# A change to a kernel

A Trainium2 kernel in Tile. Each change is traced through the code before it is run; then its result is given, and at the end why.

## The inputs

From the reference program:

~~~python
D_MODEL = 1024
BATCH = 1
SEQ = 256
DEPTH = 1
MLSTM_HEADS = 4
MLSTM_HEAD_DIM = 256
MLSTM_WIDTH = MLSTM_HEADS * MLSTM_HEAD_DIM
MLSTM_CONV = 4
MLSTM_CHUNK = 64
MOBA_HEADS = 8
MOBA_HEAD_DIM = 128
MOBA_WIDTH = MOBA_HEADS * MOBA_HEAD_DIM
MOBA_BLOCK = 256
MOBA_TOPK = 3
MOBA_Q_CHUNK = 32
NUM_BUCKETS = 32
REL_MAX_DISTANCE = 128
D_FF = 2816
FFN_CONV = 3
ALPHA = (2 * DEPTH) ** 0.25
BETA = (8 * DEPTH) ** -0.25
LN_EPS = 1e-5
SPLIT_SIZES = (MLSTM_WIDTH, MLSTM_WIDTH, MLSTM_WIDTH, MLSTM_WIDTH,
               MLSTM_HEADS, MLSTM_HEADS,
               MOBA_WIDTH, MOBA_WIDTH, MOBA_WIDTH,
               D_MODEL, D_MODEL)
N_IN = 4 * MLSTM_WIDTH + 2 * MLSTM_HEADS + 3 * MOBA_WIDTH + 2 * D_MODEL
MLSTM_V_START = 2 * MLSTM_WIDTH
MLSTM_F_START = 4 * MLSTM_WIDTH + MLSTM_HEADS
MOBA_V_START = 4 * MLSTM_WIDTH + 2 * MLSTM_HEADS + 2 * MOBA_WIDTH
kernel_name = "hybrid_mlstm_moba_convffn_deepnorm"
~~~

The reference program's inputs, by name, type and shape:

~~~text
x: float32 [1, 256, 1024]
w_in: float32 [1, 1024, 9224]
b_in: float32 [1, 9224]
conv_qk: float32 [1, 4, 2048]
mlstm_norm: float32 [1, 1024]
rel_bias: float32 [32, 8]
w_branch_a: float32 [1, 1024, 1024]
w_branch_b: float32 [1, 1024, 1024]
w_out: float32 [1, 1024, 1024]
ln1_g: float32 [1, 1024]
ln1_b: float32 [1, 1024]
w_up: float32 [1, 1024, 5632]
conv_ffn: float32 [1, 3, 5632]
w_down: float32 [1, 2816, 1024]
ln2_g: float32 [1, 1024]
ln2_b: float32 [1, 1024]
~~~

## The kernel

This version passes the check below. Parts that the changes do not touch are left out, as marked.

~~~python
import math
from contextlib import ExitStack
import numpy as np
import concourse.bass as bass
import concourse.tile as tile
from concourse import mybir
from concourse._compat import with_exitstack
F32 = mybir.dt.float32
F32R = mybir.dt.float32r
BF16 = mybir.dt.bfloat16
AF = mybir.ActivationFunctionType
ALU = mybir.AluOpType
PSUM = bass.MemoryType.PSUM
DRAM = bass.MemoryType.DRAM
P = 128
S = 256
D = 1024
KT = D // P
NG = 4
# ... lines 20 to 34 left out
def chunk_order():
    order = [("o", c) for c in range(4)]
    for g in range(NG):
# ... lines 38 to 45 left out
    assert sum(k == "up" for k, _ in order) == NF and sum(k == "dn" for k, _ in order) == NF // 2
# ... lines 47 to 55 left out
class Kernel:
    def __init__(self, ctx, tc, wst, wif, xt, x, vec, rows, bif, rel, ident, onehot, out):
# ... lines 58 to 63 left out
        self.evac, self.side_pe, self.side_elem, self.mixed = {}, {}, {}, {}
    def load(self, s):
        if s >= len(self.order):
            return
        t = self.stream.tile([P, 2048], F32, tag="raw", name=f"raw{s}", bufs=3)
        for c in (slice(0, 1024), slice(1024, 2048)) if s < 9 else (slice(0, 2048),):
            self.nc.sync.dma_start(t[:, c], self.wst[s, :, c])
        self.raw[s] = t
    def split_into(self, wh, wl, raw):
        self.nc.scalar.copy(wh, raw)
        self.nc.vector.tensor_sub(wl, raw, wh.bitcast(F32))
# ... lines 75 to 77 left out
    def split_parts(self, s):
# ... lines 79 to 84 left out
        else:
            wh = self.stream.tile([P, WCOLS], F32R, tag="wh", name=f"wh{s}", bufs=3)
            wl = self.stream.tile([P, WCOLS], F32R, tag="wl", name=f"wl{s}", bufs=3)
            a = shift(*self.order[s])
        e, z, n, _ = odd(*self.order[s])
# ... lines 90 to 97 left out
        return [lambda c=c: self.split_into(*c) for c in cuts]
    def row_sums(self, n):
        s, raw = self.summed[n]
        for k in range(2):
            self.nc.scalar.activation(self.st[0]["r"], raw[:, k * D:(k + 1) * D], AF.Copy,
                                      accum_out=self.sums[:, n, k, 0:1])
    def split_sums(self, n):
        s, _ = self.summed.pop(n)
        a = self.col(s, D)
        wh, wl = (bass.AP(t.tensor, t.offset + D, [list(t.ap[0]), [a, 2], [1, 2]]) for t in self.w[s])
        self.split_into(wh, wl, self.sums[:, n])
    def col(self, s, c):
        e, z, n, _ = odd(*self.order[s])
        return c + (e if c >= 256 else 0) + (z if c >= 2048 - n else 0)
    def mm3(self, ps, ah, al, bh, bl, start, stop, first=None, only=(0, 1, 2)):
# ... lines 113 to 116 left out
    def mm_feat(self, s, ps, xh, xl, mid=None):
        wh, wl = self.w.pop(s)
        _, _, n, first = odd(*self.order[s])
        ks = list(range(KT))
        for i, j in enumerate((1, 0) if first and n == P else (0, 1)):
# ... lines 122 to 128 left out
    def mm_tok(self, s, ps, xh, xl, toks=(0, 1), kouter=False, ks=range(KT), first=None, only=(0, 1, 2),
               ends=(0, KT - 1)):
        todo = [(k, t) for k in ks for t in toks] if kouter else [(k, t) for t in toks for k in ks]
        for k, t in todo:
            c = slice(t * P, (t + 1) * P)
# ... lines 134 to 137 left out
    def ps_main(self, name):
        return self.psum.tile([P, 2, 256], F32, tag="mm", name=name, bufs=3)
    def ps_side(self, shape, name):
        return self.psum.tile(shape, F32, tag="sd", name=name, bufs=5)
    def run(self):
        tc, nc, ctx = self.tc, self.nc, self.ctx
        const = ctx.enter_context(tc.tile_pool(name="const", bufs=1))
        self.stream = ctx.enter_context(tc.tile_pool(name="stream", bufs=3))
        self.psum = ctx.enter_context(tc.tile_pool(name="psum", bufs=1, space=PSUM))
        dram = ctx.enter_context(tc.tile_pool(name="dram", bufs=1, space=DRAM))
        self.const = const
        ctx.enter_context(tc.manual_schedule())
        y_cm = tc.tile_pool(name="y", bufs=1, side="right")
        yp = y_cm.__enter__()
        mix_cm = tc.tile_pool(name="mix", bufs=1)
        mp = mix_cm.__enter__()
        self.yp, self.mp = yp, mp
        pre_cm = tc.tile_pool(name="pre", bufs=1)
# ... lines 156 to 176 left out
        yah, yal = (yp.tile([P, KT * S + 64], F32R, name=n) for n in ("yah", "yal"))
        self.yah, self.yal = (t[:, 0:KT * S].rearrange("p (k s) -> p k s", k=KT) for t in (yah, yal))
# ... lines 179 to 182 left out
        raw = [self.stream.tile([P, 2048], F32, tag="raw", name=f"raw{s}", bufs=3) for s in range(2)]
        raw += [self.sg["gb"].rearrange("p k s -> p (k s)"), sigo.rearrange("p k s -> p (k s)")]
        whl = [tuple(self.stream.tile([P, WCOLS], F32R, tag=n, name=f"{n}{s}", bufs=3) for n in ("wh", "wl"))
               for s in (0, 2, 3)]
        whl.insert(1, tuple(t[:, 24:24 + KT * S] for t in (yah, yal)))
# ... lines 188 to 190 left out
        cut = [(k // 4, slice(k % 4 * 512, k % 4 * 512 + 512)) for k in range(KT)]
        pieces = {0: 1, 1: 1, 2: 1, 3: 1, 4: 2, 6: 2}
        for k, (s, c) in enumerate(cut):
            dma(xraw[:, k], self.xt_d[:, k])
            for t in (2, 3, s) if k < 2 else (2, s, 3):
                if t == s:
                    dma(raw[s][:, c], self.wst[s, :, c])
                elif k in pieces:
                    d = slice(k * 256, (k + pieces[k]) * 256)
                    dma(raw[t][:, d], self.wst[t, :, d])
                if t == 3 and k == 0:
                    nc.gpsimd.dma_start(self.wif, self.wif_d)
            if k == 3:
                dma(brow.rearrange("p (a d) -> p a d", a=2), self.rows_d[0:2, :].unsqueeze(0))
                dma(bif, self.bif_d.to_broadcast([P, 8]))
        nc.gpsimd.partition_broadcast(bo, brow[:, 0:D])
        nc.gpsimd.partition_broadcast(self.bvm, brow[:, D:2 * D])
        twice = (2, NB)
        small = [(vec, self.vec_d), (ident, self.ident_d)]
        for t, d in ((rel, self.rel_d.unsqueeze(0).to_broadcast([*twice, 8])),
                     (onehot, self.onehot_d[:, 0:S].unsqueeze(0).to_broadcast([*twice, S]))):
            small.append((t, d))
        v3 = [t.rearrange("p (k f) -> p k f", k=KT) for t in whl[3]]
        for k, (s, c) in enumerate(cut):
            self.split_into(xth[:, k], xtl[:, k], xraw[:, k])
            if k == 0:
                nc.gpsimd.tensor_copy(self.xfirst, xth[:, 0, 0:P])
            n = pieces.get(k, 0)
            d = slice(k * 256, (k + n) * 256)
            if n:
                self.split_into(whl[2][0][:, d], whl[2][1][:, d], raw[2][:, d])
            if k >= 2:
                self.split_into(whl[s][0][:, c], whl[s][1][:, c], raw[s][:, c])
            if k == 0:
                self.split_into(v3[0][:, :, 256:264], v3[1][:, :, 256:264], self.wif)
            if n:
                self.split_into(*(t[:, k:k + n, 0:256] for t in v3),
                                raw[3][:, d].rearrange("p (k f) -> p k f", k=n))
            if k < 2:
                self.split_into(whl[s][0][:, c], whl[s][1][:, c], raw[s][:, c])
        both = xp.tile([2 * NB, 8], F32R, name="relhl")
        oneh = self.ybl.rearrange("p k s -> p (k s)")[0:2 * NB, 0:S]
        def rel_split():
            nc.scalar.copy(both, rel)
            nc.scalar.copy(oneh, onehot)
            nc.vector.tensor_sub(both[NB:], rel[NB:], both[NB:].bitcast(F32))
        self.step_o(whl, bo)
        for s in range(4, 9):
            if s == 7:
                self.split(4)
            self.load(s)
            if s < 6:
                for _ in range(2):
                    dma(*small.pop(0))
        g = nc.gpsimd
        self.hl = {n: (mp.tile([P, 2, S], F32R, name=n + "h"), mp.tile([P, 2, S], F32R, name=n + "l"))
                   for n in ("qm", "km", "kb")}
        self.qb = [mp.tile([P, 2, P], d, name=f"qb{n}") for n, d in (("h", F32R), ("l", F32R), ("f", F32))]
        self.kbf = mp.tile([P, 2, P], F32, name="kbf")
        self.vb = [mp.tile([P, S], d, name=f"vb{n}") for n, d in (("h", F32R), ("l", F32R), ("f", F32))]
        self.vmh = mp.tile([P, 2, 258], F32R, name="vmh")
        self.vml = mp.tile([P, 2, 258], F32R, name="vml")
        for j in range(2):
            g.memset(self.vmh[:, j, 256:258].bitcast(F32), 1.0)
            g.memset(self.vml[:, j, 256:258].bitcast(F32), 0.0)
        self.cbuf = mp.tile([P, 2, S + 3], F32, name="cbuf")
        for j in range(2):
            g.memset(self.cbuf[:, j, 0:3], 0.0)
        self.nM = mp.tile([P, S], F32, name="nM")
        self.nMb = mp.tile([P, S], F32, name="nMb")
        self.toe = mp.tile([P, 2, S], F32, name="toe")
        self.cv = {n: mp.tile([P, 2, S], F32, name="cv" + n) for n in ("qm", "km")}
        self.ones4 = xp.tile([4, 2 * S], F32, name="ones4")
        g.memset(self.ones4[:, 0:S], 1.0)
        g.memset(self.ones4[:, S:2 * S], 0.0)
        self.mhalf = const.tile([P, 2], F32, name="mhalf")
        for j in range(2):
            g.memset(self.mhalf[:, j:j + 1], -0.5)
        N = len(self.order)
        self.start_g = {}
        for s, (kind, i) in enumerate(self.order):
            if kind == "qm":
                self.start_g[i] = s
        self.pst = {}
        self.rel_bias_expand(both, oneh, rel_split)
        self.gates_schedule(bif)
        for gi in range(NG):
# ... lines 278 to 283 stand in the diff
        ffn_cm = tc.tile_pool(name="ffn", bufs=1)
        ahead_cm = tc.tile_pool(name="ahead", bufs=1, side="right")
        first = {k: self.order.index((k, 0)) for k in ("wa", "wo", "up")}
        for f in [self.gate_sums] + self.o_sums:
            f()
        self.split(5)
        for s, (kind, i) in list(enumerate(self.order))[4:]:
            if s == 10:
                pre_cm.__exit__(None, None, None)
                self.open_att(att_cm.__enter__())
            if s == first["wa"]:
                self.elem_work(s)
                att_cm.__exit__(None, None, None)
                mix_cm.__exit__(None, None, None)
                self.open_post(post_cm.__enter__())
                mg = mg_cm.__enter__()
                self.mgh = mg.tile([P, KT, S], F32R, name="mgh")
                self.mgl = mg.tile([P, KT, S], F32R, name="mgl")
            if s == first["wo"]:
                self.elem_work(s)
                y_cm.__exit__(None, None, None)
                zp = ahead_cm.__enter__()
                for j in range(2):
                    self.extra[first["up"] + j] = tuple(
                        zp.tile([P, 2112], F32R, name=f"ahead{n}{j}") for n in "hl")
            if s == first["up"]:
                self.elem_work(s)
                mg_cm.__exit__(None, None, None)
                self.fp = ffn_cm.__enter__()
                self.fp.tile([P, 24], F32, name="gap")
            late = s == first["up"]
            self.elem_work(s, [] if late else self.split_parts(s + 2))
            self.load(s + 5)
            if s in (first["wo"], first["wo"] + 1):
                self.split(s + 4)
            getattr(self, "step_" + kind)(s, i)
            for f in self.side_pe.pop(s, []):
                f()
            if late:
                self.split(s + 2)
        self.finish()
        ahead_cm.__exit__(None, None, None)
        ffn_cm.__exit__(None, None, None)
        post_cm.__exit__(None, None, None)
    def elem_work(self, s, split=()):
        work = self.evac.pop(s - 1, [])
        work = (list(work) if isinstance(work, (list, tuple)) else [work]) + self.side_elem.pop(s, [])
        work = self.mixed.pop(s, lambda w: w)(work)
        split = list(split)
        for f in work:
            if f is not None:
                f()
            elif split:
                split.pop(0)()
        for f in split:
            f()
    def open_att(self, ap):
        self.ap = ap
        self.pt = [(ap.tile([P, 2, P], F32R, name=f"pth{i}"), ap.tile([P, 2, P], F32R, name=f"ptl{i}"),
                    ap.tile([P, P], F32, name=f"ptf{i}")) for i in range(2)]
    def backward(self, t):
        return bass.AP(t.tensor, t.offset + S - 1, [list(t.ap[0]), [-1, S]])
    def load_band(self, g):
        t = self.table[2 * g:2 * g + 2, 1:S + 1].unsqueeze(0)
        rows = bass.AP(t.tensor, t.offset, [[1, P], *t.ap[1:]])
        self.nc.gpsimd.dma_start(self.toe, rows)
    def step_o(self, whl, bo):
        nc = self.nc
        mm = nc.tensor.matmul
        banks = [[self.ps_side([P, 512], f"ps_o0{t}") for t in "ab"]]
        banks += [[t.rearrange("p a b -> p (a b)")[:, 0:n] for t in (self.ps_main(f"ps_o{c}a"),
                                                                   self.ps_side([P, 2, 256], f"ps_o{c}b"))]
                  for c, n in ((2, 256), (3, 264))]
        self.psg = banks[2]
        def rows(k):
            a, b = (t[:, k % 4 * 512:k % 4 * 512 + 512] for t in whl[k // 4])
            for i, n in ((1, 256), (2, 264), (0, 0)) if k < 2 else ((1, 256), (0, 0), (2, 264)):
# ... lines 361 to 369 left out
        cols = [slice(0, 512), slice(512, 768), slice(768, D)]
# ... lines 371 to 378 left out
        self.side_elem.setdefault(5, []).extend([lambda i=i: sig(i) for i in range(3)])
    def step_conv(self, s, n, g):
        nc = self.nc
        ps = self.ps_main(f"ps_{n}{g}")
# ... lines 383 to 390 left out
        def taps():
            for j in range(2):
                nc.scalar.activation(buf[:, j, 3:], ps[:, j, :], AF.Identity, bias=vec[:, vb + j:vb + j + 1])
            for j in range(2):
                nc.scalar.activation(cv[:, j, :], buf[:, j, 3:], AF.Copy, scale=tap(3, j))
            for t in (2, 1, 0):
                for j in range(2):
                    nc.vector.scalar_tensor_tensor(cv[:, j, :], buf[:, j, t:t + S], tap(t, j), cv[:, j, :],
                                                   op0=ALU.mult, op1=ALU.add)
        def act():
            for m in ("qm", "km"):
                nc.scalar.activation(self.cv[m], self.cv[m], AF.Silu)
            for m in ("qm", "km"):
                self.split_into(*self.hl[m], self.cv[m])
# ... lines 405 to 409 left out
    def step_qb(self, s, g, *a):
        ps = self.ps_main(f"ps_qb{g}")
        self.mm_feat(s, ps, self.xth, self.xtl)
        h, l, f = self.qb
        self.evac[s] = lambda: self.split_heads(ps, V_BQB + 2 * g, slice(P, S), h, l, f)
    def step_kb(self, s, g, *a):
        ps = self.ps_main(f"ps_kb{g}")
        self.mm_feat(s, ps, self.xth, self.xtl)
        h, l = self.hl["kb"]
        self.evac[s] = lambda: self.split_heads(ps, V_BKB + 2 * g, slice(0, S), h, l, self.kbf)
    def split_heads(self, ps, voff, part, h, l, f):
# ... lines 421 to 426 left out
        for j in range(2):
            nc.vector.scalar_tensor_tensor(l[:, j, :], ps[:, j, part], bias[j], h[:, j, :].bitcast(F32),
                                           op0=ALU.add, op1=ALU.subtract)
    def step_vm(self, s, g, *a):
        nc = self.nc
        ps = self.ps_main(f"ps_vm{g}")
        self.mm_tok(s, [ps[:, 0, :], ps[:, 1, :]], self.xth, self.xtl, first=self.xfirst)
        tmp = self.mp.tile([P, 2, 256], F32, tag="vtmp", name=f"vtmp{g}")
        def add():
            row = self.bvm[:, g * 256:(g + 1) * 256].unsqueeze(1).to_broadcast([P, 2, 256])
            nc.vector.tensor_add(tmp, ps, row)
        def cut():
            self.split_into(self.vmh[:, :, 0:256], self.vml[:, :, 0:256], tmp)
        self.evac[s] = [add, cut]
    def step_vb(self, s, g, *a):
        nc = self.nc
        ps = self.ps_main(f"ps_vb{g}")
        self.mm_tok(s, [ps[:, 0, :], ps[:, 1, :]], self.xth, self.xtl, first=self.xfirst if g == NG - 1 else None)
        h, l, f = self.vb
        def evac():
            self.split_into(h, l, ps[:, 0, :])
            nc.scalar.copy(f, ps[:, 1, :])
# ... lines 449 to 451 left out
        ps = self.ps_main(f"ps_{n}{g}")
# ... lines 453 to 458 left out
    def step_ga(self, s, g, *a):
        self.step_gate(s, "ga", g, V_BGA)
    def step_gb(self, s, g, *a):
        self.step_gate(s, "gb", g, V_BGB)
    def rel_bias_expand(self, rel, onehot, split):
        nc = self.nc
        st = {}
        def pe():
            st["ps"] = ps = self.ps_side([8, S], "ps_rel")
            nc.tensor.matmul(ps, rel, onehot, start=True, stop=True)
        def elem():
            ev = self.xp.tile([8, LTOE], F32, name="ev")
            nc.vector.tensor_scalar(ev[:, P:LTOE], self.backward(st["ps"]), 1.0 / ATT_SCALE, None, op0=ALU.mult)
            nc.vector.memset(ev[:, 0:P], NEG)
            nc.gpsimd.dma_start(self.table, ev)
            self.load_band(0)
        self.side_elem.setdefault(4, []).append(split)
        self.mixed[4] = lambda w: w[-1:] + w[:-1]
        self.side_pe.setdefault(4, []).append(pe)
        self.side_elem.setdefault(5, []).append(elem)
    def gates_schedule(self, bif):
        nc, mp = self.nc, self.xp
        st = {}
        v = nc.vector
        def e0():
            gt = mp.tile([P, 2, 8], F32, name="gt")
            for t in range(2):
                v.tensor_add(gt[:, t, :], self.psg[t][:, 256:264], bif)
            st["gt"] = gt
        def p0():
            ps = self.ps_side([4, 2, S], "ps_gt")
            for w in range(2):
                for t in range(2):
                    nc.tensor.transpose(ps[:, w, t * P:(t + 1) * P], st["gt"][:, t, 4 * w:4 * w + 4], self.ident)
            st["ps"] = ps
        def e1():
            ps = st["ps"]
            big = mp.tile([P, KT, S], F32, tag="xraw", name="gates")
            fs, t1, F, G, M, nFM, nM = (big[0:4, k, :] for k in range(7))
            v.tensor_copy(fs, ps[:, 1, :])
            v.scalar_tensor_tensor(t1, fs, -1.0, fs, op0=ALU.mult, op1=ALU.min)
            st["g"] = fs, t1, F, G, M, nFM, nM
        def e1a():
            t1 = st["g"][1]
            nc.scalar.activation(t1, t1, AF.Exp)
            nc.scalar.activation(t1, t1, AF.Ln, bias=1.0)
        def e1b():
            fs, t1, F, G, M, nFM, nM = st["g"]
            one = self.ones4[:, 0:S]
            v.scalar_tensor_tensor(fs, fs, 0.0, t1, op0=ALU.min, op1=ALU.subtract)
            v.tensor_tensor_scan(F, one, fs, 0.0, op0=ALU.mult, op1=ALU.add)
        def e1c():
            fs, t1, F, G, M, nFM, nM = st["g"]
            v.tensor_sub(G, st["ps"][:, 0, :], F)
            v.tensor_tensor_scan(M, self.ones4[:, S:2 * S], G, 0.0, op0=ALU.max, op1=ALU.max)
        def e1d():
            fs, t1, F, G, M, nFM, nM = st["g"]
            v.tensor_scalar(self.nM[0:4, :], M, -1.0, None, op0=ALU.mult)
            v.scalar_tensor_tensor(nFM, F, -1.0, M, op0=ALU.mult, op1=ALU.subtract)
            st.update(G=G, nFM=nFM)
            nc.sync.dma_start(self.mrows, self.nM[0:4, :])
        def p1():
            ps = self.ps_side([P, 2, 2, 4], "ps_gc")
            for w, n in enumerate(("G", "nFM")):
                for t in range(2):
                    nc.tensor.transpose(ps[:, w, t, :], st[n][:, t * P:(t + 1) * P], self.ident[0:4, 0:4])
            st["gc"] = ps
        def e2():
            self.gcol = self.const.tile([P, 2, 4], F32, name="gcol")
            self.floor = self.const.tile([P, 2, 4], F32, name="floor")
            nc.scalar.copy(self.gcol, st["gc"][:, 0])
            self.floor_exp = lambda: nc.scalar.activation(self.floor, st["gc"][:, 1], AF.Exp)
        b = self.start_g[0]
        self.gate_sums = e0
        self.side_pe.setdefault(b, []).append(p0)
        self.mixed[b + 1] = lambda w: w[0:1] + [e1, None, None] + w[1:] + [e1a]
# ... lines 535 to 545 stand in the diff
            qh, ql = self.hl["qm"]
            kh, kl = self.hl["km"]
            pss = self.ps_side([P, 2, S], f"pss{g}")
            for k in range(2):
                self.mm3(pss[:, 1, :], kh[:, k, 0:P], kl[:, k, 0:P], qh[:, k, :], ql[:, k, :], k == 0, k == 1)
            for k in range(2):
                nc.tensor.matmul(pss[:, 0, P:], self.cv["km"][:, k, P:], self.cv["qm"][:, k, P:],
                                 start=k == 0, stop=k == 1)
            st["pss"] = pss
        def el_w():
            if g == 0:
                self.gate_cols()
            wt = self.ap.tile([P, 3, P], F32, tag="wt", name=f"wt{g}")
            psw = self.nMb
            a.activation(wt[:, 0, :], psw[:, P:], AF.Exp, bias=self.gcol[:, 1, g:g + 1])
            a.activation(wt[:, 1:3, :], psw, AF.Exp, bias=self.gcol[:, 0, g:g + 1])
            nc.gpsimd.affine_select(wt[:, 0:2, :], wt[:, 0:2, :], pattern=[[0, 2], [1, P]], base=0,
                                    channel_multiplier=-1, compare_op=ALU.is_ge, fill=0.0)
            st["wt"] = wt
        def el_s():
            sp = st["wt"]
            src = st["pss"].rearrange("p t c -> p (t c)")[:, P:]
            v.scalar_tensor_tensor(sp.rearrange("p t c -> p (t c)"), src, 1.0 / 16.0,
                                   sp.rearrange("p t c -> p (t c)"), op0=ALU.mult, op1=ALU.mult)
            sph = self.ap.tile([P, 3, P], F32R, tag="sph", name=f"sph{g}")
            spl = self.ap.tile([P, 3, P], F32R, tag="spl", name=f"spl{g}")
            a.copy(sph, sp)
            st["sp"] = (sph, spl)
            st["spf"] = sp
        def el_s2():
            sph, spl = st["sp"]
            v.tensor_sub(spl, st["spf"], sph.bitcast(F32))
        def pe_n():
            sph, spl = st["sp"]
            n0 = self.ps_side([P, 258], f"psn0_{g}")
            n1 = self.ps_side([P, 258], f"psn1_{g}")
            vh, vl = self.vmh, self.vml
            self.mm3(n0, sph[:, 1, :], spl[:, 1, :], vh[:, 0, :], vl[:, 0, :], True, True)
            self.mm3(n1, sph[:, 2, :], spl[:, 2, :], vh[:, 0, :], vl[:, 0, :], True, False)
            self.mm3(n1, sph[:, 0, :], spl[:, 0, :], vh[:, 1, :], vl[:, 1, :], False, True)
            st["n"] = (n0, n1)
        def el_n1():
            mv = self.ap.tile([P, 2, 2], F32, tag="mv", name=f"mv{g}")
            den = self.ap.tile([P, 2], F32, tag="den", name=f"den{g}")
            scl = self.ap.tile([P, 2], F32, tag="scl", name=f"scl{g}")
            yt = self.ap.tile([P, 2, S], F32, tag="yt", name=f"yt{g}")
            bs = self.ap.tile([P, 2, 6], F32, tag="bs", name=f"bs{g}")
            n = st["n"]
            T = range(2)
            for t in T:
                v.bn_stats(bs[:, t, :], n[t][:, 0:S])
            for t in T:
                v.tensor_scalar(den[:, t:t + 1], n[t][:, S:S + 1], -1.0, None, op0=ALU.mult)
            for t in T:
                v.scalar_tensor_tensor(den[:, t:t + 1], n[t][:, S:S + 1], self.floor[:, t, g:g + 1], den[:, t:t + 1],
                                       op0=ALU.max, op1=ALU.max)
            for t in T:
                v.bn_aggr(mv[:, t, :], bs[:, t, :])
            v.reciprocal(den, den)
            st["nn"] = mv, den, scl, yt
        def el_n1b():
            mv, den, scl, yt = st["nn"]
            n = st["n"]
            for t in range(2):
                v.scalar_tensor_tensor(yt[:, t, :], n[t][:, 0:S], mv[:, t, 0:1],
                                       self.sigo[:, t, g * S:(g + 1) * S], op0=ALU.subtract, op1=ALU.mult)
                if t == 0:
                    v.tensor_mul(scl, mv[:, :, 1], den)
            v.tensor_mul(scl, scl, den)
            v.tensor_scalar(scl, scl, EPS, None, op0=ALU.add)
            nc.gpsimd.tensor_tensor(scl, scl, self.mhalf, op=ALU.pow)
            st["yt"], st["scl"], st["den"] = yt, scl, den
        def el_n2():
            yt, scl = st["yt"], st["scl"]
# ... lines 620 to 625 stand in the diff
                for t in range(2):
                    nc.tensor.transpose(psy[:, j, t * P:(t + 1) * P], st["yt"][:, t, j * P:(j + 1) * P], self.ident)
            st["psy"] = psy
        def el_y():
# ... lines 630 to 638 stand in the diff
            ps = self.ps_side([P, 2, S], f"psl{g}_{i}")
            def own():
                nc.tensor.matmul(ps[:, 0, 0:P], qf[:, i, :], self.kbf[:, i, :], start=True, stop=True)
            first = g == NG - 1 and i == 0
            if first:
                own()
            self.mm3(ps[:, 1, :], qh[:, i, :], ql[:, i, :], kh[:, i, :], kl[:, i, :], True, True)
            if not first:
                own()
            st["l", i] = ps
        def el_l(i):
            h = 2 * g + i
            ps = st["l", i]
            lg = self.ap.tile([P, 3, P], F32, tag="lg", name=f"lg{h}", bufs=2)
            mx = self.ap.tile([P, 2], F32, tag="mx", name=f"mx{h}", bufs=2)
            sm = self.ap.tile([P, 2], F32, tag="sm", name=f"sm{h}", bufs=2)
            toe = self.backward(self.toe[:, i, :])
            seg = ((lg[:, 0, :], ps[:, 0, 0:P], toe[:, P:2 * P]),
                   (lg[:, 1:3, :].rearrange("p t c -> p (t c)"), ps[:, 1, :], toe))
            for t, (o, p, tb) in enumerate(seg):
                v.tensor_tensor_reduce(out=o, in0=p, in1=tb, scale=ATT_SCALE, scalar=-3.0e38, op0=ALU.add, op1=ALU.max,
                                       accum_out=mx[:, t:t + 1])
            v.tensor_scalar(mx, mx, -1.0, None, op0=ALU.mult)
            st["p", i] = lg
            st["m", i] = seg, mx, sm
        def el_e(i):
            seg, mx, sm = st["m", i]
            for t, (o, p, tb) in enumerate(seg):
                a.activation(o, o, AF.Exp, bias=mx[:, t:t + 1], accum_out=sm[:, t:t + 1])
        def el_l2(i):
            seg, mx, sm = st["m", i]
            v.reciprocal(sm, sm)
            for t, (o, p, tb) in enumerate(seg):
                a.activation(o, o, AF.Copy, scale=sm[:, t:t + 1])
        def pe_t(i):
            ps = self.ps_side([P, 3, P], f"pst{g}_{i}")
            for k in range(3):
                nc.tensor.transpose(ps[:, k, :], st["p", i][:, k, :], self.ident)
# ... lines 677 to 682 stand in the diff
        def pe_o():
            ps = self.ps_side([P, 2, S], f"pso{g}")
            vh, vl, vf = self.vb
            for i in range(2):
                th, tl, tf = self.pt[i]
                c = slice(i * P, (i + 1) * P)
                mm = nc.tensor.matmul
                mm(ps[:, i, :], vh[:, c], th, start=True, stop=False)
                mm(ps[:, i, P:], vf[:, c], tf, start=False, stop=False)
                mm(ps[:, i, :], vh[:, c], tl, start=False, stop=False)
                mm(ps[:, i, :], vl[:, c], th, start=False, stop=True)
            st["o"] = ps
        def el_o():
            ps = st["o"]
            for i in range(2):
                h = 2 * g + i
                bias = self.vec[:, V_BVB + h:V_BVB + h + 1]
                a.activation(self.ybh[:, h, :], ps[:, i, :], AF.Identity, bias=bias)
                v.scalar_tensor_tensor(self.ybl[:, h, :], ps[:, i, :], bias, self.ybh[:, h, :].bitcast(F32),
# ... lines 702 to 707 stand in the diff
        at(self.side_elem, 3 + o, row_m)
        at(self.side_pe, 4 + o, pe_s)
        at(self.side_pe, 4 + o, lambda: pe_l(0))
        at(self.side_pe, 5 + o, lambda: pe_l(1))
        at(self.side_pe, 5 + o, pe_n)
        if o:
            self.mixed[b + 6] = lambda w: [el_w, lambda: el_l(0), w[0], lambda: el_e(0), el_s, lambda: el_l2(0),
                                           el_s2] + w[1:]
        else:
            self.mixed[b + 5] = lambda w: [w[0], el_w, lambda: el_l(0), w[1], lambda: el_e(0), el_s,
# ... lines 718 to 731 stand in the diff
        self.xtok = pp.tile([P, 2, D], F32, name="xtok")
        nc.gpsimd.dma_start(self.xtok, self.x_d.rearrange("(t p) d -> p t d", p=P))
        self.load_ln_rows(0)
        self.x1 = pp.tile([P, 2, D], F32, name="x1")
        self.x1h = pp.tile([P, KT, S], F32R, name="x1h")
        self.x1l = pp.tile([P, KT, S], F32R, name="x1l")
    def load_ln_rows(self, i):
        self.lnrow = []
        for j in range(2):
            t = self.pp.tile([P, D], F32, tag=f"lnrow{j}", name=f"lnrow{i}{j}")
            self.nc.gpsimd.dma_start(t, self.rows_d[2 + 2 * i + j:3 + 2 * i + j, :].to_broadcast([P, D]))
            self.lnrow.append(t)
    def step_wa(self, s, c, *a):
        nc = self.nc
        ps = self.ps_main(f"ps_wa{c}")
        self.mm_feat(s, ps, self.yah, self.yal)
        def evac():
            ga = self.sg["ga"][:, 2 * c:2 * c + 2, :]
            nc.scalar.activation(ga, ga, AF.Sigmoid)
            nc.vector.tensor_mul(ga, ps, ga)
        self.evac[s] = evac
    def step_wb(self, s, c, *a):
        nc = self.nc
        ps = self.ps_main(f"ps_wb{c}")
        self.mm_feat(s, ps, self.ybh, self.ybl)
        def evac():
            ga = self.sg["ga"][:, 2 * c:2 * c + 2, :]
            gb = self.sg["gb"][:, 2 * c:2 * c + 2, :]
            h, l = self.mgh[:, 2 * c:2 * c + 2, :], self.mgl[:, 2 * c:2 * c + 2, :]
            nc.scalar.activation(gb, gb, AF.Sigmoid)
            nc.vector.tensor_mul(gb, ps, gb)
            nc.vector.tensor_add(gb, gb, ga)
            nc.scalar.copy(h, gb)
            nc.vector.tensor_sub(l, gb, h.bitcast(F32))
        self.evac[s] = evac
    def step_wo(self, s, c, *a):
        nc, v = self.nc, self.nc.vector
        if c == 0:
            self.st = [self.ln_tiles(f"1_{t}") for t in range(2)]
            a0 = [self.ps_side([P, 512], f"mix0{h}") for h in range(2)]
            a1 = [self.ps_side([P, 512], "mix10"), self.ps_side([P, 256], "mix11"), self.ps_side([P, 256], "mix12")]
            self.acc = [a0, a1]
            self.dst = [[a0[0][:, 0:256], a0[0][:, 256:512], a0[1][:, 0:256], a0[1][:, 256:512]],
                        [a1[0][:, 0:256], a1[0][:, 256:512], a1[1], a1[2]]]
        w0 = s - c
        def mm(t, cc, ks=range(KT)):
            self.mm_tok(w0 + cc, [self.dst[0][cc], self.dst[1][cc]], self.mgh, self.mgl, toks=(t,), ks=ks)
        def pre(t, cols, bank):
            self.ln_part(self.st[t], self.xtok[:, t, :], self.acc[t][bank], cols)
        if c == 0:
            self.mm_tok(s, [self.dst[0][0], self.dst[1][0]], self.mgh, self.mgl, kouter=True)
        elif c == 1:
            for cc in (1, 2, 3):
                mm(0, cc)
                if cc == 2:
                    pre(0, (0, 512), 0)
            def evac():
                pre(0, (512, 1024), 1)
                self.ln_scale(self.st[0])
                self.x1_tok(0)
            self.evac[s] = evac
        elif c == 2:
            mm(1, 1)
            self.w.pop(w0 + 1)
            mm(1, 2)
            self.w.pop(w0 + 2)
            self.side_pe.setdefault(s, []).append(lambda: self.x1_transpose(0, 0))
            self.evac[s] = [lambda: self.x1_split(0, 0)]
        else:
            pre(1, (0, 512), 0)
            pre(1, (512, 768), 1)
            mm(1, 3, range(0, 5))
            self.x1_transpose(0, 1)
            self.x1_split(0, 1)
            mm(1, 3, range(5, KT))
            self.w.pop(w0 + 3)
# ... lines 808 to 812 left out
    def ln_tiles(self, name):
        pp = self.pp
        return {"r": pp.tile([P, D], F32, tag="lnr", name="r" + name, bufs=2),
                "bs": pp.tile([P, 3, 6], F32, tag="lnbs", name="bs" + name, bufs=2),
                "mv": pp.tile([P, 2], F32, tag="lnmv", name="mv" + name, bufs=2),
                "rs": pp.tile([P, 1], F32, tag="lnrs", name="rs" + name, bufs=2), "n": 0}
    def ln_part(self, st, res, acc, cols):
        v = self.nc.vector
        c = slice(*cols)
        v.scalar_tensor_tensor(st["r"][:, c], res[:, c], ALPHA, acc, op0=ALU.mult, op1=ALU.add)
# ... lines 823 to 832 left out
    def ln_center(self, st, cols):
        v = self.nc.vector
        for c in cols:
            v.scalar_tensor_tensor(st["r"][:, c], st["r"][:, c], st["mv"][:, 0:1], self.lnrow[0][:, c],
                                   op0=ALU.subtract, op1=ALU.mult)
    def ln_gain(self, out, st, cols):
        v = self.nc.vector
        for c in cols:
            v.scalar_tensor_tensor(out[:, c], st["r"][:, c], st["rs"], self.lnrow[1][:, c],
                                   op0=ALU.mult, op1=ALU.add)
    def x1_tok(self, t):
        for h in range(2):
            self.ln_apply(self.x1[:, t, :], self.st[t], [slice(h * 512 + q * 256, h * 512 + q * 256 + 256)
                                                         for q in range(2)])
    def x1_transpose(self, t, h):
        ps = self.ps_main(f"ps_t{t}{h}").rearrange("p a b -> p (a b)")
# ... lines 849 to 852 left out
    def x1_split(self, t, h):
        k = slice(4 * h, 4 * h + 4)
        tk = slice(t * P, (t + 1) * P)
        self.split_into(self.x1h[:, k, tk], self.x1l[:, k, tk],
                        self.pst.pop((t, h)).rearrange("p (a b) -> p a b", a=4))
    def step_up(self, s, i, *a):
# ... lines 859 to 861 left out
        if i < 2:
# ... lines 863 to 870 left out
            if i == 0:
# ... lines 872 to 875 left out
                self.side_pe.setdefault(s, []).append(trans)
# ... lines 877 to 879 left out
            def copy():
                for j in range(2):
                    self.nc.scalar.copy(tu[:, j], self.pt_up[j])
            def back():
                for j in range(2):
                    ps = self.ps_side([P, 2, S], f"ps_upT{j}")
                    for f in range(2):
                        for t in range(2):
                            self.nc.tensor.transpose(ps[:, f, t * P:(t + 1) * P], tu[:, j, t, f * P:(f + 1) * P],
                                                     self.ident)
                    self.pt_up[j] = ps
            self.evac[s] = copy
            self.back = back
            self.up_parts = [self.up_evac(j, lambda j=j: self.pt_up[j]) for j in range(2)]
            return
        ps = self.ps_main(f"ps_up{i}")
        self.mm_feat(s, ps, self.x1h, self.x1l, self.back if i == 2 else None)
# ... lines 897 to 902 left out
    def up_evac(self, i, get_ps):
        v, act, pp = self.nc.vector, self.nc.scalar, self.fp
        st = {}
# ... lines 906 to 908 left out
        def conv():
            ps = get_ps()
            cu = st["cu"] = pp.tile([P, 2, S], F32, tag="cu", name=f"cu{i}", bufs=3)
            for j in range(2):
                act.activation(cu[:, j, :], ps[:, j, :], AF.Copy, scale=tap(2, j))
            for t in (1, 0):
                o = 2 - t
                for j in range(2):
                    v.scalar_tensor_tensor(cu[:, j, o:], ps[:, j, :S - o], tap(t, j), cu[:, j, o:],
                                           op0=ALU.mult, op1=ALU.add)
        def gate():
            cu = st["cu"]
            hh = pp.tile([P, S], F32R, tag="hh", name=f"hh{i}", bufs=6)
            hl = pp.tile([P, S], F32R, tag="hlo", name=f"hl{i}", bufs=6)
# ... lines 923 to 927 left out
            self.split_into(hh, hl, cu[:, 0, :])
# ... lines 929 to 934 left out
    def step_dn(self, s, d, *a):
        nc = self.nc
        if d == 0:
            self.st = [self.ln_tiles(f"2_{t}") for t in range(2)]
# ... lines 939 to 948 left out
        def mm(dd, kk, t, ps, cols, fresh=0, more=False):
# ... lines 950 to 957 left out
        if d < d0:
# ... lines 959 to 963 left out
            if d == d0 - 1:
                r = self.st[1]["r"]
                def so_far(q):
                    ps, cols = self.acc[1][q]
                    c = slice(*cols)
                    nc.vector.scalar_tensor_tensor(r[:, c], self.x1[:, 1, c], ALPHA, ps, op0=ALU.mult, op1=ALU.add)
                def total():
                    nc.scalar.activation(self.st[0]["r"], r, AF.Copy, accum_out=self.few[:, 0:1])
                def keep():
                    nc.scalar.copy(self.unit, self.ident)
                    self.split_into(*self.res, r[:, 512:768])
# ... lines 975 to 978 left out
        if d == d0:
# ... lines 980 to 982 left out
            nc.scalar.activation(self.few[:, 7:8], self.mhalf[:, 0:1], AF.Sqrt, scale=-1.0)
            self.evac[s] = [lambda: part(0, 0), lambda: part(0, 1), lambda: self.ln_scale(self.st[0]),
                            lambda: self.ln2_out(0)]
        else:
# ... lines 987 to 993 left out
            else:
                for k in ks:
                    mm(*k, 1, p1[:, 0:258], (768, D + 2), 2 * d0)
                for i, h in enumerate(self.res):
# ... lines 998 to 1000 left out
    def ln2_out(self, t):
        r = self.st[t]["r"]
        for h in range(2):
            self.ln_apply(r, self.st[t], [slice(h * 512 + q, h * 512 + q + 256) for q in (0, 256)])
# ... lines 1005 to 1007 left out
    def finish(self):
# ... lines 1009 to 1011 left out
        gain, bias = self.lnrow
        total, mean, s0, s1, base, sq, rs, part = (self.few[:, i:i + 1] for i in range(8))
        ps = self.acc[1][1][0]
        lo, mid, hi = slice(0, 512), slice(512, 768), slice(768, D)
        v.tensor_scalar(mean, ps[:, 256:257], total, 1.0 / D, op0=ALU.add, op1=ALU.mult)
        act.activation(junk, r[:, lo], AF.Square, bias=mean, scale=-1.0, accum_out=s0)
        v.scalar_tensor_tensor(r[:, hi], ps[:, 0:256], mean, r[:, hi], op0=ALU.subtract, op1=ALU.add)
        act.activation(junk[:, 0:256], r[:, hi], AF.Square, scale=1.0 / 32.0, accum_out=s1)
        v.scalar_tensor_tensor(c[:, lo], r[:, lo], mean, gain[:, lo], op0=ALU.subtract, op1=ALU.mult)
        g.tensor_scalar(s0, s0, 1.0 / D, EPS, op0=ALU.mult, op1=ALU.add)
        v.tensor_scalar(part, mean, 1.0 / 32.0, None, op0=ALU.mult)
        v.tensor_mul(c[:, hi], r[:, hi], gain[:, hi])
        g.tensor_tensor(base, s0, s1, op=ALU.add)
        act.activation(junk[:, 0:256], self.quarter, AF.Square, bias=part, scale=-1.0 / 32.0, accum_out=sq)
        v.scalar_tensor_tensor(c[:, mid], self.quarter, mean, gain[:, mid], op0=ALU.subtract, op1=ALU.mult)
        act.activation(rs, sq, AF.Sqrt, bias=base)
        v.reciprocal(rs, rs)
        for q in (slice(0, 384), slice(384, 768), hi):
            v.scalar_tensor_tensor(c[:, q], c[:, q], rs, bias[:, q], op0=ALU.mult, op1=ALU.add)
# ... lines 1031 to 1034 left out
def odd(kind, i):
    if kind == "kb":
        return 0, 8, 128, False
    if kind == "ga" and i < NG - 1:
# ... lines 1039 to 1052 left out
def _layout(w_in, b_in, conv_qk, mlstm_norm, rel_bias, w_branch_a, w_branch_b, w_out, ln1_g, ln1_b, w_up, conv_ffn,
# ... lines 1054 to 1061 left out
    for s, (kind, i) in enumerate(order):
# ... lines 1063 to 1092 left out
def kernel(**inputs):
    import concourse.bacc as _bacc
    from concourse.bass_utils import run_bass_kernel_spmd as _run
    inputs = {k: np.asarray(v) for k, v in inputs.items()}
# ... lines 1097 to 1100 left out
    for name in _INS:
        a = np.ascontiguousarray(lay[name])
        arrays[f"in_{name}_dram"] = a
        args.append(nc.dram_tensor(f"in_{name}_dram", a.shape, mybir.dt.from_np(a.dtype), kind="ExternalInput").ap())
# ... lines 1105 to 1109 left out
~~~

## The check

Each version is built for the chip and then run in the instruction-level simulator with its race detector on. The run must end, and the outputs must be finite and agree with the reference within bounds. A version can fail by a data race, a semaphore race, a deadlock, NaN or inf, wrong values, a read of memory that it has not written, or a refusal by the build. The simulator fills memory that was never written with NaN and refuses most reads of bytes that still belong to an earlier tile. Tile gives a tile its slot at its first write; tiles of one tag take their slots in the order in which the code first writes them, while other ready work may be reordered; a deadlock over slots is found when the kernel is built.

## Change 1, to the kernel above

~~~diff
--- before.py
+++ after.py
@@ -278,6 +278,8 @@
             self.group_schedule(gi)
         self.table = dram.tile([8, LTOE], F32, name="table")
         self.mrows = dram.tile([4, S], F32, name="mrows")
+        self.flip = [[dram.tile([P, n * P], F32, name=f"flip{g}{i}") for i, n in enumerate((3, 3, 4))]
+                     for g in range(NG - 1)]
         att_cm = tc.tile_pool(name="att", bufs=1)
         post_cm = tc.tile_pool(name="post", bufs=1)
         mg_cm = tc.tile_pool(name="merged", bufs=1)
@@ -535,11 +537,26 @@
         self.mixed[b + 2] = lambda w: w + [e1b, None, e1c, None, e1d]
         self.side_pe.setdefault(b + 5, []).append(p1)
         self.gate_cols = e2
+    def turn(self, t):
+        n = t.shape[1]
+        tmp = self.ap.tile([P, 4 * P], F32, tag="turn", name="turn", bufs=2)[:, 0:n * P]
+        self.nc.vector.transpose(tmp.rearrange("p (b c i) -> p c b i", b=4, c=n),
+                                 t.rearrange("p c (b i) -> p c b i", b=4))
+        return tmp
+    def turn_in(self, t, d):
+        f = d.shape[1] // 4
+        t = t.rearrange("p c s -> p (c s)").rearrange("p (a f) -> p a f", a=4)
+        for b in range(4):
+            self.nc.sync.dma_start(t[32 * b:32 * b + 32],
+                                   d[:, b * f:b * f + f].rearrange("(a j) f -> j a f", a=4))
+    def turned(self, t):
+        return t.rearrange("p c s -> p (c s)").rearrange("p (a c i) -> p c a i", a=4, i=32)
     def group_schedule(self, g):
         nc = self.nc
         v, a = nc.vector, nc.scalar
         st = {}
         b = self.start_g[g]
+        flip = g < NG - 1
         def row_m():
             nc.sync.dma_start(self.nMb, self.mrows[g:g + 1, :].to_broadcast([P, S]))
         def pe_s():
@@ -620,6 +637,14 @@
             v.tensor_mul(scl, scl, st["den"])
             for t in range(2):
                 a.activation(yt[:, t, :], yt[:, t, :], AF.Copy, scale=scl[:, t:t + 1])
+        def dve_t(i):
+            st["f", i] = self.turn(st["p", i])
+        def dve_y():
+            st["f", 2] = self.turn(st["yt"].rearrange("p t (j d) -> p (t j) d", j=2))
+        def out(i):
+            nc.sync.dma_start(self.flip[g][i], st["f", i])
+        def back(i):
+            self.turn_in(st["p", i] if i < 2 else st["yt"].rearrange("p t (j d) -> p (t j) d", j=2), self.flip[g][i])
         def pe_y():
             psy = self.ps_side([P, 2, S], f"psy{g}")
             for j in range(2):
@@ -630,9 +655,14 @@
             for j in range(2):
                 c = 2 * g + j
                 gain = self.vec[:, V_NORM + c:V_NORM + c + 1]
-                a.activation(self.yah[:, c, :], st["psy"][:, j, :], AF.Copy, scale=gain)
-                v.scalar_tensor_tensor(self.yal[:, c, :], st["psy"][:, j, :], gain, self.yah[:, c, :].bitcast(F32),
-                                       op0=ALU.mult, op1=ALU.subtract)
+                h, l = self.yah[:, c, :], self.yal[:, c, :]
+                if flip:
+                    y = self.turned(st["yt"].rearrange("p t (j d) -> p (t j) d", j=2))[:, j::2]
+                    h, l = (t.rearrange("p (t a i) -> p t a i", t=2, a=4) for t in (h, l))
+                else:
+                    y = st["psy"][:, j, :]
+                a.activation(h, y, AF.Copy, scale=gain)
+                v.scalar_tensor_tensor(l, y, gain, h.bitcast(F32), op0=ALU.mult, op1=ALU.subtract)
         def pe_l(i):
             qh, ql, qf = self.qb
             kh, kl = self.hl["kb"]
@@ -677,6 +707,12 @@
             st["t", i] = ps
         def el_t(i):
             th, tl, tf = self.pt[i]
+            if flip:
+                ps = self.turned(st["p", i])
+                th, tl, tf = (t.rearrange("p c (a i) -> p c a i", a=4) for t in (th, tl, tf.unsqueeze(1)))
+                self.split_into(th, tl, ps[:, 0:2])
+                a.copy(tf, ps[:, 2:3])
+                return
             ps = st["t", i]
             self.split_into(th, tl, ps[:, 0:2, :])
             a.copy(tf, ps[:, 2, :])
@@ -702,6 +738,9 @@
                                        op0=ALU.add, op1=ALU.subtract)
         def at(where, k, f):
             where.setdefault(b + k, []).append(f)
+        def wrap(k, f):
+            inner = self.mixed.get(b + k, lambda w: w)
+            self.mixed[b + k] = lambda w: f(inner(w))
         if g:
             at(self.side_elem, 1, lambda: self.load_band(g))
         o = int(g < NG - 1)
@@ -718,14 +757,25 @@
                                            lambda: el_l2(0), el_s2] + w[2:]
         if g == 0:
             at(self.side_elem, 6, lambda: self.floor_exp())
-        at(self.side_pe, 6 + o, lambda: pe_t(0))
-        at(self.side_pe, 6 + o, lambda: pe_t(1))
-        self.mixed[b + 6 + o] = lambda w: [lambda: el_l(1), lambda: el_e(1), el_n1] + w + [lambda: el_l2(1), el_n1b]
-        at(self.side_pe, 7 + o, pe_y)
-        at(self.side_pe, 7 + o, pe_o)
-        self.mixed[b + 7 + o] = lambda w: [lambda: el_t(0), el_n2, lambda: el_t(1)] + w
-        at(self.side_elem, 8 + o, el_y)
-        at(self.side_elem, 8 + o, el_o)
+        if flip:
+            at(self.side_elem, 6, lambda: dve_t(0))
+            self.mixed[b + 7] = lambda w: ([lambda: out(0), lambda: el_l(1), lambda: el_e(1), el_n1] + w
+                                           + [lambda: el_l2(1), el_n1b, lambda: dve_t(1)])
+            self.mixed[b + 8] = lambda w: [lambda: back(0), lambda: out(1), el_n2] + w + [dve_y]
+            wrap(9, lambda w: [lambda: back(1), lambda: out(2)] + w + [lambda: el_t(0)])
+            wrap(10, lambda w: [lambda: back(2), lambda: el_t(1)] + w)
+            at(self.side_pe, 10, pe_o)
+            at(self.side_elem, 11, el_o)
+            at(self.side_elem, 11, el_y)
+            return
+        at(self.side_pe, 6, lambda: pe_t(0))
+        at(self.side_pe, 6, lambda: pe_t(1))
+        self.mixed[b + 6] = lambda w: [lambda: el_l(1), lambda: el_e(1), el_n1] + w + [lambda: el_l2(1), el_n1b]
+        at(self.side_pe, 7, pe_y)
+        at(self.side_pe, 7, pe_o)
+        self.mixed[b + 7] = lambda w: [lambda: el_t(0), el_n2, lambda: el_t(1)] + w
+        at(self.side_elem, 8, el_y)
+        at(self.side_elem, 8, el_o)
     def open_post(self, pp):
         nc = self.nc
         self.pp = pp
~~~

### Trace

1. The diff, hunk by hunk.
   - `self.flip`: nine DRAM tiles for g = 0..2, of shape [128, 384], [128, 384] and [128, 512], with distinct names.
   - `turn`: an SBUF tile of tag `turn`, bufs=2, 2048 bytes per partition each, and a Vector transpose. `turn_in`: four sync DMAs from DRAM into 32 partitions each. `turned`: a view only.
   - `dve_t`, `dve_y`, `out`, `back`: new closures over lg (`st["p", i]`), yt and flip.
   - `el_y`, `el_t`: a second source layout when `flip` holds.
   - `wrap` and the schedule: groups 0 to 2 lose `pe_t` and `pe_y`; `pe_o` moves to b+10, `el_o` and `el_y` to b+11. Group 3 has o = 0, so its constants 6, 7, 8 equal the old 6+o, 7+o, 8+o.

2. Layout of `turn`. With n=3 the input is lg [128,3,128] viewed as [p, c, b, i], b=4, i=32. A Vector transpose works on 32×32 blocks, as the Trainium skill's Vector engine page says. For partition group a, the block (c, b) gives tmp[32a+i, b, c, j] = lg[32a+j, c, 32b+i]. The output view `p (b c i) -> p c b i` has the same iteration shape [128,3,4,32], and all 384 columns are written. Both operands are fp32 in SBUF and start at partition 0. No printed rule refuses the three free dimensions.

3. Layout of `turn_in`. For n=3, f = 384//4 = 96. At b=0 the DMA writes partitions 0..31 from `d[:, 0:96]`, at b=2 partitions 64..95 from columns 192..287, at b=3 partitions 96..127 from columns 288..383. Source `(a j) f -> j a f` is [32,4,96], as is the destination. Result: t[32b+i, a, c*32+j] = d[32a+i, b*96+c*32+j] = lg[32a+j, c, 32b+i]. The partition moves only through dim 0 on the SBUF side; the reorder of rows is on the DRAM side.

4. Does `turned` undo the rest? The view `p (a c i) -> p c a i` reads element [q, c, a, j] = lg[32a+j, c, q], which is block c transposed with row 32a+j. That equals the old `pst` content [q, c, row]. `th` as `p c (a i)` takes it in order, and `tf.unsqueeze(1)` becomes [128,1,4,32] against `ps[:, 2:3]`. The values match.

5. The y case. `p t (j d) -> p (t j) d` gives c = 2t+j, n=4, f=128. `[:, j::2]` picks c=0,2 for j=0 and c=1,3 for j=1, hence t=0,1 for that j; the destination is `p (t a i)`. The old `psy[:, j, t*P:...]` held the same transposes. Shapes are [128,2,4,32] on all operands, and `h.bitcast(F32)` keeps element size.

6. Does every source exist before use? The order starts with four `o` chunks, so b=4 for g=0, and the old `open_att` at s=10 comes in time for `el_w` at b+6. At s=b+6 the wrapper gives el_w, el_l(0), w[0], el_e(0), el_s, el_l2(0), el_s2, then w[1:]. `dve_t(0)` is appended to side_elem, so it comes behind the popped evac entry. Could it become w[0]? Groups 1 and 2 had nothing in side_elem at b+6, so the passing `w[0]` must be an evac item; group 0 also has `floor_exp` in front. So `dve_t(0)` lands after `el_l2(0)`, with lg normalised and `st["p", 0]` set.

7. At b+7: out(0), el_l(1), el_e(1), el_n1, w, el_l2(1), el_n1b, dve_t(1). At b+8: back(0), out(1), el_n2, w, dve_y. At b+9: back(1), out(2), w, el_t(0). At b+10: back(2), el_t(1), w, then pe_o. At b+11: el_o, el_y. Each read follows its write: flip[g][0] is filled by out(0) before back(0), flip[g][2] by out(2) before back(2), and `el_n2` scales yt before `dve_y`.

8. Could a DMA read flip before its write lands, since the skill's DMA page says one queue does not order two DMAs? The flip buffers are pool tiles, so Tile records the write and the four reads as a dependency and emits the completion waits. `back` overwriting lg is likewise held behind `dve_t`, and el_t waits on all four writers.

9. Slots. Tag `turn`, bufs=2: dve_t(0) slot 0, dve_t(1) slot 1, dve_y reuses slot 0 after out(0), issued a step earlier. Next group's dve_t(0) at b+14 reuses after out(1). No slot waits on a later instruction. The sync queue also carries `load(s+5)`, but every out and back depends only on work written earlier, so no cycle forms.

10. Lifetimes lengthened. lg now lives to b+10; with eight steps per group (b = 4, 12, 20, 28) its next first write is at b+14, or b+13 for group 3. yt lives to b+11, the next yt is at b+15 or b+14. pt is read by pe_o at b+10 and rewritten by the next group at b+17 or b+15. vb is read at b+10 = b'+2; the order lines are left out, but it is the same three tiles in every group and Tile orders a following evac behind the matmuls.

11. Dictionary clashes. `wrap(9)` and `wrap(10)` touch b'+1 and b'+2; group b' assigns mixed only at +5 to +8, and `gates_schedule` uses b+1 and b+2 of group 0 only. For group 2 (b=20) the end is 31, before group 3's mixed[33], whose w[0] and w[1] are untouched. `el_y` at 31 precedes wa at 36.

12. PSUM. `sd` keeps five slots; three users per group vanish for groups 0 to 2, and pso at b+10 is released by el_o before pss at b+13. `self.flip` is set after `group_schedule` but read only when closures run.

13. Space: att grows by 4096 bytes to about 19 KB. It opens where `pre` was closed. The printed `xp` tiles include the 8192-byte `xraw` and the 2048-byte `ones4`; brow and bo are on hidden lines. The total cannot be formed, so some doubt stays.

14. Forecast: no printed line breaks. The riskiest access is the round trip through flip and back into lg; the tracked tiles and the index identity in steps 2 to 5 close it. The remaining risk is a build refusal over SBUF space or the strided Vector transpose.

Verdict before the run: it passes the check (chance of passing: 77 in 100).

### Result

The version was refused by the build.

~~~text
AssertionError: scalar_tensor_tensor: in0 lowers to [[512, 128], [64, 2], [128, 4], [1, 32]], which has 3 free dimensions of more than one element; the compiler back end takes at most two besides the partition dimension (contiguous dimensions merge: slice or rearrange the operand so that they do, or issue one scalar_tensor_tensor per outer index) (the compiler back end: "ScalarTensorTensor instruction requires 2D or 3D inputs")
  line 1084, in tile_hybrid_layer: Kernel(ctx, tc, *args).run()
  line 317, in run: self.elem_work(s, [] if late else self.split_parts(s + 2))
  line 337, in elem_work: f()
  line 665, in el_y: v.scalar_tensor_tensor(l, y, gain, h.bitcast(F32), op0=ALU.mult, op1=ALU.subtract)
~~~

## Trying a fix

The message refuses in0 of the `scalar_tensor_tensor` in `el_y`: beside the partition pair [512, 128] it has [64, 2], [128, 4] and [1, 32], and only two free dimensions are allowed. `turned` views yt with n=4: c steps 32, a steps 128, i steps 1. The change's `[:, j::2]` makes the c step 64 with count 2. An i run covers 32 elements and four a steps cover 512, so nothing merges. Each Vector operand must lose one dimension; one instruction per token half t leaves [128, 4] and [1, 32]. Reordering columns would not help, since `turn_in` fixes the row blocks. The `activation` before it was accepted. `el_t` has three free dimensions too, but uses `copy` and `tensor_sub`, which the build had already taken at b+9 and b+10; no other printed `scalar_tensor_tensor` takes a `turned` view.

~~~diff
--- before.py
+++ after.py
@@ -663,5 +663,6 @@
                     y = st["psy"][:, j, :]
                 a.activation(h, y, AF.Copy, scale=gain)
-                v.scalar_tensor_tensor(l, y, gain, h.bitcast(F32), op0=ALU.mult, op1=ALU.subtract)
+                for lo, x, hi in [(l[:, t], y[:, t], h[:, t]) for t in range(2)] if flip else [(l, y, h)]:
+                    v.scalar_tensor_tensor(lo, x, gain, hi.bitcast(F32), op0=ALU.mult, op1=ALU.subtract)
         def pe_l(i):
             qh, ql, qf = self.qb
~~~

Each in0 becomes [128, 4, 32] with two free dimensions, and output and in1 have the same shape, so the refusal goes. The two calls cover t=0 and t=1 of the same 256 columns; group 3 keeps its single call. No tile, slot or byte is added, only six Vector instructions over three groups. What may still show is a fault the refusal hid: SBUF space for `turn`, a lifetime, or wrong values from the round trip. The index identity speaks against the last. Chance of passing: 80 in 100.

The patched version passed the check.

The run confirms that the refusal is gone and that the check finds nothing behind it; the patched version was not run on a chip. The patch cures the fault for the check, at one more `scalar_tensor_tensor` per `j`. Two readings in the cause are false. "Reordering columns would not help": `turn_in` belongs to the change, and order (t, a, j, i) would merge t and a. "Each Vector operand must lose one dimension": `l` and `h` cover 256 contiguous columns.

## Why change 1 failed

The rule is the one in the build's message: a `scalar_tensor_tensor` operand may keep at most two free dimensions after contiguous ones merge. It counts the dimensions of the lowered operand, so equal shapes on all operands do not meet it. Before the change, in0 was `st["psy"][:, j, :]`, 256 contiguous columns, which is one free dimension; group 3 still reads that.

On a chip. The build refuses this version, so no program exists and nothing reaches a chip.

The trace in hindsight. Step 5 went wrong. It wrote "Shapes are [128,2,4,32] on all operands" and closed on equal shapes, without working out the strides of `[:, j::2]` or asking what `scalar_tensor_tensor` accepts. Step 2 met the same question for the transpose and closed it with "No printed rule refuses the three free dimensions", an absence of a rule. The build reached `el_y`, so the earlier transposes were traced without this refusal, and the patched version passed with them unchanged.

Step 14's "no printed line breaks" is false for the same line of `el_y`. It named the DRAM round trip as the riskiest access, and its remaining doubt mentioned space and the transpose, never `el_y`. Step 12's "before pss at b+13" is one step late where the next group is group 3: its o is 0, so its `pe_s` runs at b+12, which still comes after `el_o` at b+11. The ordering in step 6 and the index identity of steps 4 and 5 hold; the fault was in operand form, not values.

To carry over. When a change gives `scalar_tensor_tensor` a rearranged or strided operand, write out its step and count pairs, merge those that are contiguous, and count the free dimensions left: more than two is refused by the build.
